# A change to a kernel

A Trainium2 kernel in raw Bass. Each change is traced through the code before it is run; then its result is given, and at the end why.

## The inputs

From the reference program:

~~~python
D_MODEL = 1024
BATCH = 1
SEQ = 2048
DEPTH = 1
DEC_BATCH = 1
DEC_SEQ = 32
PAST_LEN = 2048
CHUNK = 64
POOL_WINDOWS = (2, 4, 8, 16)
N_POOL_GROUPS = 4
POOL_GROUP_DIM = 128
POOL_WIDTH = N_POOL_GROUPS * POOL_GROUP_DIM
POOL_OUT_GROUP = D_MODEL // N_POOL_GROUPS
POOL_BUF = max(POOL_WINDOWS) - 1
N_HEADS = 8
N_KV_HEADS = 2
HEAD_DIM = 64
Q_GROUP = N_HEADS // N_KV_HEADS
ATTN_WIDTH = N_HEADS * HEAD_DIM
KV_WIDTH = N_KV_HEADS * HEAD_DIM
WINDOW = 128
WINDOW_CHUNKS = WINDOW // CHUNK
ROPE_DIM = HEAD_DIM // 4
ROPE_THETA = 500000.0
D_FF = 4 * D_MODEL
RMS_EPS = 1e-6
IN_WIDTH = POOL_WIDTH + ATTN_WIDTH + 2 * KV_WIDTH + 2 * D_MODEL
kernel_name = "hybrid_pool_swa_sink_streaming_step"
_drawn_inputs = setup_inputs
def setup_inputs(seed: int = 0) -> dict:
    key = jax.random.key(seed)
    ks = jax.random.split(key, 20)
    f32 = jnp.float32
    kv_buf = min(WINDOW, PAST_LEN)
    n = lambda k, s, sc: jax.random.normal(k, s, f32) * sc
    return {
        "x_prompt": n(ks[0], (BATCH, SEQ, D_MODEL), 1.0),
        "x_sample": n(ks[1], (DEC_BATCH, DEC_SEQ, D_MODEL), 1.0),
        "cache_k": n(ks[2], (DEPTH, DEC_BATCH, kv_buf, N_KV_HEADS, HEAD_DIM), 1.0),
        "cache_v": n(ks[3], (DEPTH, DEC_BATCH, kv_buf, N_KV_HEADS, HEAD_DIM), 1.0),
        "state_pool": n(ks[4], (DEPTH, DEC_BATCH, POOL_BUF, POOL_WIDTH), 1.0),
        "norm_mix": 1.0 + n(ks[5], (DEPTH, D_MODEL), 0.02),
        "w_in": n(ks[6], (DEPTH, D_MODEL, IN_WIDTH), D_MODEL ** -0.5),
        "sinks": n(ks[7], (DEPTH, N_HEADS), 0.5),
        "w_pool": n(ks[8], (DEPTH, N_POOL_GROUPS, POOL_GROUP_DIM, POOL_OUT_GROUP), POOL_GROUP_DIM ** -0.5),
        "pool_scale": 1.0 + n(ks[9], (DEPTH, D_MODEL), 0.02),
        "w_attn_up": n(ks[10], (DEPTH, ATTN_WIDTH, D_MODEL), ATTN_WIDTH ** -0.5),
        "w_out": n(ks[11], (DEPTH, D_MODEL, D_MODEL), D_MODEL ** -0.5),
        "norm_mlp": 1.0 + n(ks[12], (DEPTH, D_MODEL), 0.02),
        "w_up": n(ks[13], (DEPTH, D_MODEL, D_FF), D_MODEL ** -0.5),
        "w_down": n(ks[14], (DEPTH, D_FF, D_MODEL), D_FF ** -0.5),
        "norm_final": 1.0 + n(ks[15], (D_MODEL,), 0.02),
    }
def setup_inputs(seed=0):
    import zlib
    import numpy as np
    out = dict(_drawn_inputs(seed))
    spreads = {}
    factors = {'sinks': 8.0, 'pool_scale': 6.159, 'norm_mlp': 3.367, 'norm_final': 2.844}
    for name, (base, spread) in spreads.items():
        noise = np.random.default_rng([zlib.crc32(name.encode()), seed]).standard_normal(out[name].shape)
        drawn = base * np.exp(spread * noise) if base else spread * noise
        out[name] = __import__('jax').numpy.asarray(drawn.astype(out[name].dtype))
    for name, factor in factors.items():
        out[name] = (out[name] * factor).astype(out[name].dtype)
    return out
~~~

## The kernel

This version passes the check below. Parts that the changes do not touch are left out, as marked.

~~~python
from contextlib import ExitStack
import numpy as np
import concourse.bass as bass
from concourse import mybir
F32 = mybir.dt.float32
F32R = mybir.dt.float32r
ALU = mybir.AluOpType
ACT = mybir.ActivationFunctionType
AX = mybir.AxisListType.X
P = 128
D = 1024
KD = D // P
SEQ, DEC = 2048, 32
TB = 512
NB = SEQ // TB
# ... lines 16 to 19 left out
NJ = 4
# ... lines 21 to 25 left out
DFF = 4096
NQ = DFF // D
WIDTH = P * KD
CMAX = TB + DEC
XW = 16 + TB
XWMAX = XW + 16 + DEC
KEYS_S = DEC + CH
EPS = 1e-6
SCALE = HD ** -0.5
MASKED = -1e30
ORD = [0, 4, 1, 5, 2, 6, 3, 7]
# ... lines 37 to 42 left out
UNITS = M_MLP + 2 * KD * NQ
AO_WIDTH = (NJ + 1) * P
RAW = 4
K_HALF = TB // 2 + CH
# ... lines 47 to 53 stand in the diff
PHASES = 2 * NQ
# ... lines 55 to 57 left out
TOKENS = PHASES * NT7
RING = 8
# ... lines 60 to 73 left out
        at = 7 * (GATES + m // 2) + 9.2 + 2 * (m % 2)
# ... lines 75 to 80 left out
NM = len(MTOK)
TT = NM + TOKENS
def place_of(key):
    return next(i for i, at in enumerate(KEYS) if at >= key)
ATT_AT = [place_of(31 + 4 * n) for n in range(NC + 2)]
TRANSPOSE_AT = place_of(28)
# ... lines 87 to 93 stand in the diff
SUM_UNITS = [2 * p if p < GATES else 2 * GATES + 4 * (p - GATES) for p in range(NPAIR)]
# ... lines 95 to 100 left out
def build(nc, x0, x123, weights, consts, vectors, tables, state_s, kcache_t, vcache, kold, vold,
          y0, y123, k_new, v_new, p_new, k_old_out, v_old_out, ks_new, vs_new, ps_new):
    with ExitStack() as ctx:
        def sem(name):
            return ctx.enter_context(nc.semaphore(name))
        class Signal:
            def __init__(self, name, items):
                self.sem = sem(name)
                self.count = {item: n + 1 for n, item in enumerate(items)}
        def cols(b):
            return CMAX if b == 0 else TB
        def nchunks(b):
            return NC + 1 if b == 0 else NC
# ... lines 114 to 118 left out
        def place(name, shape, at, dt=F32):
            return nc.alloc_sbuf_tensor_at(name, shape, dt, offset=at)
# ... lines 121 to 125 left out
        xT = own("xT", [P, KD, CMAX])
        at_n, at_m = region(2 * n7_bytes), region(2 * n7_bytes)
        at_w, at_r, at_z = region(RING * 2 * QW * 4), region(RAW * WIDTH * 4), region(2 * 8 * HT * 4)
        rms, acc = own("rms", [P, CMAX]), own("acc", [P, CMAX])
# ... lines 130 to 135 left out
        eps_tile = own("eps", [P, 1])
# ... lines 137 to 142 left out
        midH, midL = place("midH", [P, KD, CMAX], at_m, F32R), place("midL", [P, KD, CMAX], at_m + n_bytes, F32R)
        mid_low = at_m + n_bytes
        m_tail = at_m + 2 * n_bytes
# ... lines 146 to 155 left out
        half_bytes = RING * QW * 4
        wring = place("wring", [P, RING, 2, QW], at_w, F32R)
        wm = place("wm", [P, 2, 2, WIDTH], at_w, F32R)
        xb_0, xb_b = place("xb0", [P, G, XWMAX], at_w + half_bytes), place("xb1", [P, G, XW], at_m)
# ... lines 160 to 176 stand in the diff
        def mix_set(p):
            return x_set if p % 2 else mid_set if p < GATES else att_set
        n_split = len(SPLIT_PHASES) * PAIRS
        sums_d = nc.dram_tensor("weight_sums", [PHASES * PAIRS, P, 4, QW], F32, kind="Internal").ap()
# ... lines 181 to 191 left out
        eps = eps_tile[:, :]
        smax, negm, sinkd, esink, rsum, den, rden = (columns[:, i, :] for i in range(7))
        prod = [ctx.enter_context(nc.psum_tensor(f"prod{i}", [P, 2, 512], F32)) for i in range(2)]
        auxA = ctx.enter_context(nc.psum_tensor("auxA", [P, 2, 512], F32))
        auxB = ctx.enter_context(nc.psum_tensor("auxB", [P, 2, 512], F32))
        def pview(t, b):
            return t[:, 0:2, 0:CMAX // 2] if b == 0 else t[:, 0:1, 0:TB]
        def sview(ap, b):
            return ap[:, 0:cols(b)].rearrange("p (s n) -> p s n", s=2 if b == 0 else 1)
# ... lines 201 to 214 left out
        def mix_b(p):
            return prod[p % 2][:, 1, HT:TB]
        def mix_tiles(p):
            kind, m = WIN[p]
            if kind == "xp":
# ... lines 220 to 225 stand in the diff
        def out_bank(n):
            return prod[n // 2 % 2][:, n % 2, :]
        def z(j, lo, hi, step=1):
            return zt[:, j % 2, lo:hi:step, :]
# ... lines 230 to 240 left out
        set_out = [sem(f"set_out{i}") for i in range(2)]
# ... lines 242 to 249 left out
        later = range(1, NB)
# ... lines 251 to 268 left out
        s_tmp = Signal("qk_copied", [(0, i) for i in range(NJ + 1)])
        s_vn = Signal("v_normed", [(0,)])
        s_q = Signal("rotated", [(b, i) for b in blocks for i in range(5)])
        s_vt = Signal("v_transposed", [(b,) for b in blocks])
        s_vA = Signal("vA_copied", [(b,) for b in blocks])
# ... lines 274 to 283 left out
        s_exp = Signal("exps", chunks)
# ... lines 285 to 293 left out
        s_pp = Signal("pool_up", tiles)
        s_pool = Signal("pool_gated", tiles)
# ... lines 296 to 309 left out
        for b in later:
            gained += [("x", b), ("h", b)]
# ... lines 312 to 318 stand in the diff
        s_m1, s_m5, s_m0, s_m3 = (Signal(f"mix_{n}", wins) for n in ("copied_P1", "copied_P5", "copied_U2", "last_quarter"))
        s_m01, s_m2 = Signal("mix_added_cb", wins), Signal("mix_added_U3", wins)
        ups = [(b, q, j) for b in later for q in range(NQ) for j in range(PAIRS)]
        s_z1, s_z2, s_z0 = (Signal(f"copied_{n}", ups) for n in ("P1", "P5", "U2"))
        s_t2, s_t1 = Signal("z2_added", ups), Signal("z01_added", ups)
        s_y01, s_y2, s_y3 = (Signal(f"relu_{n}", ups) for n in ("z01", "z2", "z3"))
# ... lines 325 to 328 left out
        def wait(eng, signal, *item):
            eng.wait_ge(signal.sem, signal.count[item])
# ... lines 331 to 335 left out
        at, landed, holder = 0, [0] * (2 * RAW), {}
# ... lines 337 to 351 left out
        set_count, landed = {}, [0, 0]
# ... lines 353 to 378 left out
        def wait_plain(eng, n):
            eng.wait_ge(prod_done, M_MLP + n + 1)
        def wait_place(eng, b, i):
            eng.wait_ge(prod_done, UNITS + (b - 1) * TT + i + 1)
        def wait_token(eng, b, t):
# ... lines 384 to 391 stand in the diff
            if (kind, b) == ("x", 0):
                return hT[:, k, :]
            if squares_bank(kind, b):
                return acc if k == 0 else auxA[:, 1, :]
# ... lines 396 to 398 left out
        def _(sp):
# ... lines 400 to 460 left out
            for i in range(RAW, M_MLP):
                load_mixer_unit(i)
                if i == M_OUT + 2:
                    sp.wait_ge(mix_out[1], mix_count(NPAIR - 2))
                    sp.dma_start(xT[:, :, :], x0).then_inc(x_again, 16)
            for n in range(2 * KD * NQ):
                load_plain_unit(n)
                if n == 3:
                    wait(sp, s_h, 0, KD - 1)
                    sp.dma_start(xT[:, :, 0:TB], x123[0, :, :, :]).then_inc(x_in, 16)
            ahead = 0
            for b in later:
                for i in range(-RING if b == 1 else 0, TT):
                    if (b, i) == (1, -RING):
# ... lines 475 to 482 stand in the diff
                    nb, n = (b, i + RING) if i + RING < TT else (b + 1, i + RING - TT)
                    if nb < NB and presplit(n):
                        if i >= 0:
# ... lines 486 to 492 stand in the diff
                        sp.dma_start(xT[:, :, 0:TB], x123[b - 1, :, :, :]).then_inc(x_again, 16)
                    t = i - NM
                    if b + 1 < NB and 0 <= t < NT7 and t % 3 == 2 and t // 3 < KD:
                        k = t // 3
                        if k == 0:
                            wait(sp, s_h, b, KD - 1)
                        sp.dma_start(xT[:, k, 0:TB], x123[b, :, k, :]).then_inc(x_in, 16)
            sp.wait_ge(copy_out, 32)
        @block.tensor
        def _(pe):
# ... lines 503 to 506 left out
            def three(out, b, wslot, off, high, low, k, first, last):
                wh, wl = wslot[:, 0, off:off + P], wslot[:, 1, off:off + P]
                stream(out, b, wh, high[:, k, :], first, False)
                stream(out, b, wh, low[:, k, :], False, False)
                return stream(out, b, wl, high[:, k, :], False, last)
# ... lines 512 to 527 left out
            def mixer_product(i):
                kind, m = MIXER[i]
# ... lines 530 to 542 stand in the diff
                        wait(pe, s_nL, "x", 0, k)
# ... lines 544 to 730 left out
            def plain_down(q):
                for i in range(KD):
# ... lines 733 to 737 left out
                    wslot = wm[:, i % 2]
                    for n, k in enumerate(ORD):
                        if i == 0:
# ... lines 741 to 747 stand in the diff
                j, r = ORDER[k]
                i = NM + ph * NT7 + k
                if kps[0] == 0:
                    weights_here(b, i)
                    if down:
                        if r == 1:
                            wait(pe, s_add, b, q, j - 2, 4) if j >= 2 else wait(pe, s_y3, b, q, j + 2)
# ... lines 755 to 822 left out
        def _(act):
            def copy(out, in_, scale=1.0):
                return nc.scalar.activation(out, in_, ACT.Copy, scale=scale)
# ... lines 826 to 829 left out
            def split_high_plain(n):
                wait_raw(act, "plain", 0, n)
                copy(wm[:, n % 2, 0, :], raw[:, raw_at["plain", 0, n] // 2, :]).then_inc(w_high, 1)
            def split_high_token(b, i):
                wait_raw(act, "tok", b, i)
                w = token_width(i)
                copy(wring[:, ring_slot(b, i), 0, 0:w], rawq[:, raw_at["tok", b, i], 0:w]).then_inc(w_high, 1)
# ... lines 837 to 839 left out
            def square(kind, b, k, src):
                at = norms.index((kind, b))
# ... lines 842 to 847 stand in the diff
                    wait(act, s_acc, kind, b, max(1, k - 2))
                elif at:
                    wait(act, s_acc, *norms[at - 1], KD - 1)
                nc.scalar.activation(sview(squares(kind, b, k), b if kind != "x" or b == 0 else 1),
                                     sview(src[:, tile_at(kind, b, k), :], b if kind != "x" or b == 0 else 1),
# ... lines 853 to 859 stand in the diff
                copy(nH[:, k, 0:cols(b)], src[:, k, 0:cols(b)], gain[:, k:k + 1]).then_inc(s_nH.sem, 1)
            def exps(b, c):
# ... lines 862 to 864 left out
                for i in range(n):
                    at = i % (n // KV) * w
                    nc.scalar.activation(pr[:, c % 2, i * w:(i + 1) * w], auxA[:, i * KV // n, at:at + w], ACT.Exp,
                                         bias=negm[:, i:i + 1], scale=SCALE, accum_out=rsum[:, i:i + 1])
# ... lines 869 to 881 left out
            def attention(b, n):
# ... lines 883 to 886 left out
                if 0 <= n < nchunks(b):
                    exps(b, n)
            def copy_v(b):
                wait(act, s_vt, b)
# ... lines 891 to 897 stand in the diff
                    wait(act, s_vA, b)
                if b == 0:
                    act.dma_start(ks_new, kT[:, 2 * K_HALF:]).then_inc(kv_out, 16)
                    act.dma_start(vs_new, vS[0:DEC, :]).then_inc(kv_out, 16)
                if b == NB - 1:
# ... lines 903 to 929 left out
            def gain(kind, b, m):
                j = m % PAIRS
                src, by = (xT, g_mix) if kind == "x" else (hT, g_mlp)
                if kind == "x":
                    wait(act, s_xr, b, m)
                    if b > 1 and m in (0, 1):
                        wait(act, s_L2, b - 1, NQ - 1, m + 2)
# ... lines 937 to 939 left out
                if m < PAIRS and j >= 2:
                    wait(act, s_gL5, kind, b, j - 2)
                to = z(j, 0, 2) if m < PAIRS else z(j, 3, 7, 3)
                copy(to, halves(src[:, m, 0:TB]), by[:, m:m + 1]).then_inc(s_g.sem, 1)
# ... lines 944 to 953 stand in the diff
                wait(act, s_MS, p)
# ... lines 955 to 958 left out
                copy(high[:, :, :], s_[:, 0:3, :]).then_inc(s_MH.sem, 1)
# ... lines 960 to 966 left out
            def step_0(i):
                kind, m = MIXER[i]
                if i == 1:
                    root("x", 0)
                wait_product(act, i)
                if i + 2 < M_MLP:
                    split_high(i + 2)
# ... lines 974 to 982 stand in the diff
                    nc.scalar.activation(gate, gate, ACT.Tanh, scale=0.5).then_inc(s_gp.sem, 1)
                if kind == "ga":
                    wait(act, s_gz, 0, "ga", m)
                    gate = work[:, m % 2, :]
# ... lines 987 to 989 left out
                if kind == "out":
                    wait(act, s_h, 0, m)
                    gained_high("h", 0, m)
                    square("h", 0, m, hT)
                if i == 6:
                    copy_v(0)
                attention(0, i - ATT0)
                if i - 1 in SUM_UNITS:
                    mix_sums_high(SUM_UNITS.index(i - 1))
                if i - 2 in SUM_UNITS:
                    mix_sums_out(SUM_UNITS.index(i - 2))
                if i in (8, 12, 16, 20):
                    pooled_high(0, (8, 12, 16, 20).index(i))
# ... lines 1003 to 1006 left out
            def win_step(b, p, r):
                kind, m = WIN[p]
                first, second = mix_tiles(p)
                if r == 1:
                    if kind == "gp":
                        act.wait_ge(y_out[m // 2], 16 * b)
                    elif p == 0:
                        wait(act, s_gL5, "x", b, 2)
# ... lines 1015 to 1021 stand in the diff
                    elif p > GATES:
                        wait(act, s_gat, b, m - 3)
                    copy(first[:, HT:TB], mix_a(p)).then_inc(s_m1.sem, 1)
                if r == 5:
                    copy(second[:, 0:HT], mix_c(p)).then_inc(s_m5.sem, 1)
                if r == 6:
                    copy(first[:, 0:HT], mix_a(p)).then_inc(s_m0.sem, 1)
# ... lines 1029 to 1044 left out
            def mixer_step(b, i):
# ... lines 1046 to 1059 left out
                if i == 4:
                    root("f", b - 1)
                if i in Y_AT:
                    store_y(b - 1, Y_AT.index(i))
                if i == TRANSPOSE_AT:
                    copy_v(b)
                if i in ATT_AT:
                    attention(b, ATT_AT.index(i))
                if i in POOLED_AT:
                    pooled_high(b, POOLED_AT.index(i))
                if i == CARRY_AT and b == NB - 1:
                    store_carry(b)
            def sums_high(p):
# ... lines 1073 to 1075 left out
                if split:
                    copy(high[:, :, :], s_[:, 0:3, :]).then_inc(s_SH.sem, 1)
# ... lines 1078 to 1089 left out
            def sums_step(n):
                last = PHASES * PAIRS - 1
# ... lines 1092 to 1102 left out
            def plain_up(q):
                for i in range(KD):
# ... lines 1105 to 1111 left out
                    if q == 0 and i >= 4:
# ... lines 1113 to 1115 left out
                        square("x", 1, 2 * i - 7, xT)
                    sums_step(n)
            def plain_down(q):
                for i in range(KD):
# ... lines 1120 to 1129 stand in the diff
                        if 2 <= i <= 5:
# ... lines 1131 to 1135 left out
                        copy(hT[:, m, :], hT[:, m, :], g_fin[:, m:m + 1]).then_inc(s_fg.sem, 1)
# ... lines 1137 to 1166 left out
            def up_step(b, q, k):
# ... lines 1168 to 1188 left out
                    copy_u2(b, q, 3)
# ... lines 1190 to 1195 stand in the diff
                    square_z2(b, q, 0)
# ... lines 1197 to 1223 left out
            def final_square(b, n):
# ... lines 1225 to 1227 left out
                if b + 1 < NB:
                    wait(act, s_sq, "f", b, n)
                    copy(hT[:, m, 0:TB], hT[:, m, 0:TB], g_fin[:, m:m + 1]).then_inc(s_fg.sem, 1)
            def down_step(b, q, k):
                weights_ahead(b, NM + (2 * q + 1) * NT7 + k)
                if q == 0 and b + 1 < NB and k % 3 == 2 and k // 3 < KD:
                    if k == 2:
                        act.wait_ge(x_in, 16 + 128 * b)
                    square("x", b + 1, k // 3, xT)
# ... lines 1237 to 1245 stand in the diff
                        if k in (at + 1, at + 2):
# ... lines 1247 to 1259 left out
            for b in blocks:
                if b == 0:
                    for i in range(M_MLP):
                        step_0(i)
                    root("h", 0)
                    sums_high(0)
# ... lines 1266 to 1272 stand in the diff
                for i in range(NM):
# ... lines 1274 to 1290 left out
        def _(dve):
# ... lines 1292 to 1303 left out
            def split_low_plain(n):
                dve.wait_ge(w_high, split_no["plain", 0, n])
                low(wm[:, n % 2, 1, :], raw[:, raw_at["plain", 0, n] // 2, :], wm[:, n % 2, 0, :]).then_inc(w_low, 1)
# ... lines 1307 to 1313 left out
            def add_square(kind, b, k):
# ... lines 1315 to 1330 stand in the diff
                    ins.then_inc(s_r.sem, 1)
            def gained_low(kind, b, k):
                src, gain = (xT, g_mix) if kind == "x" else (hT, g_mlp)
                wait(dve, s_nH, kind, b, k)
                n = cols(b)
                stt(out=nL[:, k, 0:n], in0=src[:, k, 0:n], scalar=gain[:, k:k + 1], in1=f(nH[:, k, 0:n]),
                    op0=ALU.mult, op1=ALU.subtract).then_inc(s_nL.sem, 1)
            def scale_angles():
                dve.wait_ge(rope_in, 32)
                wait(dve, s_r, "x", 0)
                tt(rope_0[:, :, :], rope_0[:, :, :], rms[:, :].unsqueeze(1).to_broadcast([P, 2, CMAX]), ALU.mult).then_inc(s_tab.sem, 1)
            def final(b, k):
                stt(out=hT[:, k, 0:cols(b)], in0=hT[:, k, 0:cols(b)], scalar=g_fin[:, k:k + 1],
                    in1=acc[:, 0:cols(b)], op0=ALU.mult, op1=ALU.mult).then_inc(s_y.sem, 1)
            def rotate(b, i):
# ... lines 1346 to 1352 stand in the diff
                else:
                    p = i // 2
                    q, partner = mix_tiles(p)[i % 2], zm[:, 4, :]
                    if i == 0:
                        dve.wait_ge(rope_in, 32 + 16 * b)
                    if i % 2:
                        wait(dve, s_m2, b, p)
                        wait(dve, s_m3, b, p)
                    else:
                        wait(dve, s_m01, b, p)
                link(nc.vector.stream_shuffle(partner[:, 0:n], q[:, 0:n], PARTNERS))
                tt(partner[:, 0:n], partner[:, 0:n], rope[:, 1, 0:n], ALU.mult)
                link(tt(q[:, 0:n], q[:, 0:n], rope[:, 0, 0:n], ALU.mult))
                if i == NJ:
                    by_chunk = lambda ap: ap[:, 0:TB].rearrange("p (t s n) -> p t s n", s=2, n=CH)
                    ins = tt(k_chunks, by_chunk(q), by_chunk(partner), ALU.add)
                    if b == 0:
                        ins = tt(kT[:, 2 * K_HALF:], q[:, TB:CMAX], partner[:, TB:CMAX], ALU.add)
                else:
                    by_chunk = lambda ap: ap[:, 0:TB].rearrange("p (c n) -> p c n", c=NC)
                    qC = by_block(b, qC_0, qC_b)
                    ins = tt(qC[:, :, i, :], by_chunk(q), by_chunk(partner), ALU.add)
                    if b == 0:
                        ins = tt(qS[:, i, :], q[:, TB:CMAX], partner[:, TB:CMAX], ALU.add)
                ins.then_inc(s_q.sem, 1)
                wait(dve, s_q, b, i)
# ... lines 1379 to 1406 left out
            def xp_out(m):
# ... lines 1408 to 1410 left out
                tt(to[:, XWMAX - DEC:XWMAX], src[:, 1, 240:272], rms[:, TB:CMAX], ALU.mult).then_inc(s_xb.sem, 1)
            def scale_gate(m, to):
                tt(sview(to, 0), pview(prod[m % 2], 0), sview(rms, 0), ALU.mult).then_inc(s_gz.sem, 1)
            def gate_pool(b, m):
                if b == 0:
# ... lines 1416 to 1422 stand in the diff
                wait(dve, s_ga, b, m)
                t = work[:, m % 2, :] if b == 0 else gate_tile(m)
                up = pview(prod[m % 2], 0) if b == 0 else auxA[:, m % 2:m % 2 + 1, :]
                stt(out=sview(t, b), in0=sview(t, b), scalar=1.0, in1=up, op0=ALU.add, op1=ALU.mult).then_inc(s_gat.sem, 1)
                wait(dve, s_gat, b, m)
                wait(dve, s_pool, b, m)
                stt(out=hT[:, m, 0:n], in0=hT[:, m, 0:n], scalar=p_scale[:, m:m + 1], in1=t[:, 0:n],
                    op0=ALU.mult, op1=ALU.add).then_inc(s_mrg.sem, 1)
            def merged_low(b, m):
                n = cols(b)
                wait(dve, s_mH, b, m)
                stt(out=midL[:, m, 0:n], in0=hT[:, m, 0:n], scalar=0.5, in1=f(midH[:, m, 0:n]),
                    op0=ALU.mult, op1=ALU.subtract).then_inc(s_mL.sem, 1)
            def copy_v(b):
                wait(dve, s_vA, b)
                if b > 0:
                    link(nc.vector.tensor_copy(vB[CH:P, 0, :], vB[CH:P, NT, :]))
                nc.vector.tensor_copy(vB[0:CH, 0:NT, :], vA[0:CH, :, :])
# ... lines 1441 to 1461 stand in the diff
                s_, high, low_ = mix_set(p)
                wait(dve, s_MH, p)
                low(low_[:, :, :], s_[:, 0:3, :], high[:, :, :]).then_inc(s_ML.sem, 1)
            def step_0(i):
                kind, m = MIXER[i]
                if kind == "ao":
# ... lines 1468 to 1474 stand in the diff
                if kind == "gp":
# ... lines 1476 to 1496 left out
                if i == 0:
# ... lines 1498 to 1505 stand in the diff
                    mix_sums_low(SUM_UNITS.index(i - 1))
            def win_step(b, p, r):
                first, second = mix_tiles(p)
                if r == 3:
                    wait(dve, s_m1, b, p)
                    wait(dve, s_m0, b, p)
                    tt(first, first, prod[p % 2][:, 1, :], ALU.add).then_inc(s_m01.sem, 1)
# ... lines 1513 to 1566 left out
            def plain_up(q):
                for i in range(KD):
# ... lines 1569 to 1579 left out
                    low(midL[:, m, :], y, midH[:, m, :]).then_inc(hid_low, 1)
# ... lines 1581 to 1584 left out
            def plain_down(q):
                for i in range(KD):
                    m, n = ORD[i], 16 * q + KD + i
# ... lines 1588 to 1602 stand in the diff
                            add_square("f", 0, i)
                    sums_low(n)
            def add_cb(b, q, j):
                wait(dve, s_z0, b, q, j)
                tt(z(j, 0, 2), z(j, 0, 2), banks_cb(j), ALU.add).then_inc(s_t1.sem, 1)
            def relu_z01(b, q, j):
                wait(dve, s_t1, b, q, j)
                stt(out=z(j, 0, 2), in0=z(j, 0, 2), scalar=0.0, in1=halves(rms[:, 0:TB]), op0=ALU.max,
                    op1=ALU.mult).then_inc(s_y01.sem, 1)
# ... lines 1612 to 1709 left out
            def add_product(b, q, j, r):
                m = j if r in (1, 6, 3) else j + PAIRS
                h = hT[:, m, 0:TB] if r == 3 else hT[:, m, HT:TB] if r in (1, 4) else hT[:, m, 0:HT]
                if r == 3:
                    wait(dve, s_add, b, q, j, 6)
                    tt(halves(h), halves(h), banks_cb(j), ALU.add).then_inc(s_add.sem, 1)
                else:
                    tt(h, h, bank_c(j) if r == 5 else bank_a(j), ALU.add).then_inc(s_add.sem, 1)
            def down_step(b, q, k):
                j, r = ORDER[k]
                if r != 2:
                    add_product(b, q, j, r)
# ... lines 1722 to 1737 stand in the diff
                for n, at in ((1, 11), (2, 15), (3, 17), (4, 23), (5, 25), (6, 27), (7, 27)):
# ... lines 1739 to 1773 left out
        def _(pool):
# ... lines 1775 to 1786 left out
            def sum_weights(p):
                wait_raw(pool, "plain", 0, 2 * p)
                wait_raw(pool, "plain", 0, 2 * p + 1)
                if p >= 2:
                    pool.wait_ge(set_out[p % 2], set_count[p - 2])
                sums(mlp_sets[p % 2][0], raw_at["plain", 0, 2 * p] // 2, raw_at["plain", 0, 2 * p + 1] // 2, s_S)
# ... lines 1793 to 1804 left out
            def pooling(b, g):
                w = XWMAX if b == 0 else XW
                x, diff, sq = by_block(b, xb_0, xb_b)[:, g, :], by_block(b, diff_0, diff_b), by_block(b, sq_0, sq_b)
                if b == 0:
# ... lines 1809 to 1814 stand in the diff
                    else:
# ... lines 1816 to 1821 left out
                nc.gpsimd.tensor_copy(carry[:, g, :], x[:, XW - 16:XW]).then_inc(s_carry.sem, 1)
# ... lines 1823 to 1830 left out
                tt(diff[:, 16:w], diff[:, 16:w], x[:, 16:w], ALU.subtract).then_inc(s_p.sem, 1)
            def pooled_low(b, g):
# ... lines 1833 to 1835 left out
                ins = tt(midL[:, POOLED + g, 0:TB], diff[:, 16:XW], f(midH[:, POOLED + g, 0:TB]), ALU.subtract)
                if b == 0:
                    ins = tt(midL[:, POOLED + g, TB:CMAX], diff[:, XWMAX - DEC:XWMAX], f(midH[:, POOLED + g, TB:CMAX]), ALU.subtract)
# ... lines 1839 to 1845 stand in the diff
            link(nc.gpsimd.memset(k_before, 0.0))
# ... lines 1847 to 1856 left out
                sum_mix_weights(2 * g + 5)
# ... lines 1858 to 1868 stand in the diff
                    n = cols(b - 1)
                    wait(pool, s_fg, b - 1, k)
                    tt(hT[:, k, 0:n], hT[:, k, 0:n], acc[:, 0:n], ALU.mult).then_inc(s_y.sem, 1)
                for g in range(G):
                    pooling(b, g)
                    pooled_low(b, g)
# ... lines 1875 to 1880 stand in the diff
    consts = np.concatenate([eye, np.tile(head.reshape(1, -1), (P, 1))], axis=1)
# ... lines 1882 to 1887 left out
    for at in range(0, P, half):
# ... lines 1889 to 1892 left out
def unit_layout(w_in, w_pool, w_attn_up, w_out, w_up, w_down):
# ... lines 1894 to 1896 left out
    def cols(at):
        return np.arange(at, at + P)
# ... lines 1899 to 1914 left out
    for kind, m in MIXER:
# ... lines 1916 to 1968 left out
~~~

## The check

Each version is built for the chip and then run in the instruction-level simulator with its race detector on. The run must end, and the outputs must be finite and agree with the reference within bounds. A version can fail by a data race, a semaphore race, a deadlock, NaN or inf, wrong values, a read of memory that it has not written, or a refusal by the build. The simulator fills memory that was never written with NaN and refuses most reads of bytes that still belong to an earlier tile.

## Change 1, to the kernel above

~~~diff
--- before.py
+++ after.py
@@ -47,7 +47,9 @@
 ROT = HD // 4
 PARTNERS = [(p + ROT // 2) % ROT if p < ROT else p for p in range(32)]
 POOLED = KD - G
-ATT0 = 7
+ATT0 = 8
+Q_TILE = (0, 1, 3, 4)
+ROTATE_0 = (2, 3, 5, 6, 7)
 HT = TB // 2
 QW = 4 * P
 PAIRS = 4
@@ -87,7 +89,7 @@
 ROTATE_AT = [place_of(key) for key in (7, 13, 15, 20, 23)]
 POOLED_AT = [place_of(key) for key in (33, 40, 49, 58)]
 Y_AT = [place_of(key) for key in (13, 17, 21, 25)]
-GAIN_AT = (13, 16, 19, 22)
+GAIN_AT = (6, 10, 14, 19)
 CARRY_AT = place_of(72)
 RELOAD_AT = place_of(75)
 MERGED_AT = {m: MTOK.index(("att", m)) for m in range(KD)}
@@ -160,17 +162,17 @@
         diff_0, diff_b = place("diff0", [P, XWMAX], at_w + half_bytes + 16 * XWMAX), place("diff1", [P, XW], mid_low)
         raw = place("raw", [P, RAW, WIDTH], at_r)
         rawq = place("rawq", [P, 2 * RAW, QW], at_r)
-        work = place("work", [P, 3, CMAX], at_z)
-        sq_0, sq_b = place("sq0", [P, 2, XWMAX], at_z + 12 * CMAX), place("sq1", [P, 2, XW], at_z + 20 * TB)
+        work = place("work", [P, 5, CMAX], at_z)
+        sq_0, sq_b = place("sq0", [P, 2, XWMAX], at_z + 20 * CMAX), place("sq1", [P, 2, XW], at_z + 20 * TB)
         zt = place("zt", [P, 2, 8, HT], at_z)
-        zm = place("zm", [P, 5, TB], at_z)
+        zm = place("zm", [P, 7, TB], at_z)
         def by_block(b, first, later_place):
             return first if b == 0 else later_place
         def sum_set(name, at, at_high):
             return (place(f"{name}_s", [P, 4, QW], at), place(f"{name}_h", [P, 3, QW], at_high, F32R),
                     place(f"{name}_l", [P, 3, QW], at, F32R))
-        mlp_sets = [sum_set("set0", m_tail, m_tail + 16 * QW),
-                    sum_set("set1", at_w + half_bytes, at_w + half_bytes + 16 * QW)]
+        mlp_sets = [sum_set("set0", at_w + half_bytes, at_w + half_bytes + 16 * QW),
+                    sum_set("set1", m_tail, m_tail + 16 * QW)]
         sq_f = place("sqf", [P, 2, CMAX], m_tail + 28 * QW)
         x_set = sum_set("setx", at_x, at_x + 16 * QW)
         mid_set, att_set = sum_set("setm", at_m, mid_low), sum_set("seta", n_tail + 8 * CMAX, n_tail + 24 * CMAX)
@@ -220,6 +222,8 @@
                 return xb_b[:, m, 16:XW], xb_b[:, m + 1, 16:XW]
             if kind == "gp":
                 return hT[:, m, 0:TB], hT[:, m + 1, 0:TB]
+            if p == 2:
+                return zm[:, 5, :], zm[:, 6, :]
             return zm[:, p % 2 * 2, :], zm[:, p % 2 * 2 + 1, :]
         def gate_tile(m):
             return mix_tiles(GATES + m // 2)[m % 2]
@@ -312,7 +316,11 @@
         gain_pairs = [(*n, j) for n in gained for j in range(PAIRS)]
         s_xr = Signal("x_normed", [(b, m) for b in later for m in ORD])
         s_g = Signal("gained", [(*n, m) for n in gained for m in ORD])
-        s_gT1, s_gT3, s_gT2, s_gT4 = (Signal(f"gained_{n}", gain_pairs) for n in ("T1", "T3", "T2", "T4"))
+        h_pairs, x_pairs = [("h", b, j) for b in later for j in range(PAIRS)], [("x", b, j) for b in later for j in range(PAIRS)]
+        h_T1, h_T3, h_T4 = (Signal(f"h_{n}", h_pairs) for n in ("T1", "T3", "T4"))
+        x_T1, x_T3, x_T4 = (Signal(f"x_{n}", x_pairs) for n in ("T1", "T3", "T4"))
+        T1_of, T3_of, T4_of = {"h": h_T1, "x": x_T1}, {"h": h_T3, "x": x_T3}, {"h": h_T4, "x": x_T4}
+        s_gT2 = Signal("gained_T2", gain_pairs)
         s_gH2, s_gL2, s_gH5, s_gL5 = (Signal(f"gained_{n}", gain_pairs) for n in (
             "first_high", "first_low", "rest_high", "rest_low"))
         wins = [(b, p) for b in later for p in range(NPAIR)]
@@ -384,8 +392,8 @@
             wait_place(eng, b, NM + t)
         def hid(q, i):
             return 8 * q + i + 1
-        def inverse(kind):
-            return acc if kind == "f" else rms
+        def inverse(kind, b):
+            return acc if kind == "f" or (kind == "x" and b > 0) else rms
         def squares_bank(kind, b):
             return (kind == "h" and b > 0) or (kind == "x" and b > 1) or (kind == "f" and b > 0)
         def squares(kind, b, k):
@@ -475,8 +483,7 @@
                         for p in (NPAIR - 2, NPAIR - 1):
                             sp.wait_ge(mix_out[p % 2], mix_count(p))
                     if (b, i) == (1, 4 - RING):
-                        for s in range(2):
-                            sp.wait_ge(set_out[s], set_count[PHASES * PAIRS - 2 + s])
+                        sp.wait_ge(set_out[0], set_count[PHASES * PAIRS - 2])
                     for at in raw_tokens(b, ahead - (b - 1) * TT, i + 14):
                         load_raw_token(*at)
                     ahead = max(ahead, (b - 1) * TT + i + 14)
@@ -486,7 +493,11 @@
                             wait_place(sp, b, i)
                         load_split_token(nb, n)
                     if i == 0:
-                        wait_plain(sp, 2 * KD * NQ - 1) if b == 1 else wait_place(sp, b - 1, TT - 1)
+                        if b == 1:
+                            wait_plain(sp, 2 * KD * NQ - 1)
+                            sp.wait_ge(set_out[1], set_count[PHASES * PAIRS - 1])
+                        else:
+                            wait_place(sp, b - 1, TT - 1)
                         sp.dma_start(rope_b[:, :, :], tables[:, :, b * TB:(b + 1) * TB]).then_inc(rope_in, 16)
                     if i == RELOAD_AT:
                         wait(sp, s_pv, b, NC - 1)
@@ -530,13 +541,14 @@
                 wait_split_low(pe, "mix", 0, i)
                 high, low, nk = {"ao": (attH, attL, NJ), "out": (midH, midL, KD)}.get(kind, (nH, nL, KD))
                 if kind == "ao":
-                    if m == 0:
+                    if m < 2:
                         wait(pe, s_aL, 0, nchunks(0) - 1)
+                        wait(pe, s_exp, 0, nchunks(0) - 1)
                     else:
-                        wait(pe, s_pool, 0, m - 1)
+                        wait(pe, s_pool, 0, m - 2)
                     g = m // 2
                     wait(pe, s_pL, 0, g)
-                    three(auxB, 0, wm[:, i % 2], NJ * P, midH, midL, POOLED + g, True, True).then_inc(s_pp.sem, 1)
+                    three(auxA if m % 2 else auxB, 0, wm[:, i % 2], NJ * P, midH, midL, POOLED + g, True, True).then_inc(s_pp.sem, 1)
                 wait_read(i)
                 def before(k):
                     if i == 0:
@@ -741,7 +753,7 @@
                             pe.wait_ge(hid_low, hid(q, n))
                         ins = three(prod[i % 2], 0, wslot, k * P, midH, midL, k, n == 0, n == KD - 1)
                     ins.then_inc(prod_done, 1)
-                    if (q, i) == (NQ - 1, 0):
+                    if (q, i) == (0, 0):
                         sum_squares("x", 1)
             def token(b, ph, k, kps):
                 q, down = divmod(ph, 2)
@@ -842,6 +854,8 @@
                 if squares_bank(kind, b):
                     if k == 0:
                         wait(act, s_sum, *norms[at - 1])
+                        if kind == "f" and b + 1 < NB:
+                            wait(act, s_xr, b + 1, ORD[KD - 1])
                     if k >= 2:
                         wait(act, s_acc, kind, b, k - 1)
                 elif at and k >= 2:
@@ -853,7 +867,7 @@
                                      ACT.Square).then_inc(s_sq.sem, 1)
             def root(kind, b):
                 wait(act, s_sum, kind, b)
-                nc.scalar.activation(sview(inverse(kind), b), pview(auxA, b), ACT.Sqrt, bias=eps,
+                nc.scalar.activation(sview(inverse(kind, b), b), pview(auxA, b), ACT.Sqrt, bias=eps,
                                      scale=1.0 / D).then_inc(s_root.sem, 1)
             def gained_high(kind, b, k):
                 src, gain = (xT, g_mix) if kind == "x" else (hT, g_mlp)
@@ -891,7 +905,7 @@
                 if b == 0:
                     copy(vS[0:DEC, :], auxA[0:DEC, 0, 0:P])
                 if b == 1:
-                    act.wait_ge(set_out[0], set_count[PHASES * PAIRS - 2])
+                    act.wait_ge(set_out[1], set_count[PHASES * PAIRS - 1])
                 copy(vA[:, :, :], auxA[:, 1, :].rearrange("p (t f) -> p t f", t=NT)).then_inc(s_vA.sem, 1)
                 if b in (0, NB - 1):
                     wait(act, s_q, b, NJ)
@@ -944,10 +958,10 @@
             def gain_high(kind, b, m):
                 j = m % PAIRS
                 if m < PAIRS:
-                    wait(act, s_gT1, kind, b, j)
+                    wait(act, T1_of[kind], kind, b, j)
                     copy(n7H[:, 0:2, j, :], z(j, 1, 3)).then_inc(s_gH2.sem, 1)
                 else:
-                    wait(act, s_gT4, kind, b, j)
+                    wait(act, T4_of[kind], kind, b, j)
                     copy(n7H[:, 2:7, j, :], z(j, 3, 8)).then_inc(s_gH5.sem, 1)
             def mix_sums_high(p):
                 s_, high, _ = mix_set(p)
@@ -974,9 +988,9 @@
                 else:
                     split_high_plain(i + 2 - M_MLP)
                 if kind == "qkv" and m <= NJ:
-                    if m >= 2:
-                        wait(act, s_q, 0, m - 2)
-                    copy(sview(work[:, m % 2, :], 0), pview(prod[i % 2], 0)).then_inc(s_tmp.sem, 1)
+                    if m == NJ:
+                        wait(act, s_q, 0, 0)
+                    copy(sview(work[:, Q_TILE[m % NJ], :], 0), pview(prod[i % 2], 0)).then_inc(s_tmp.sem, 1)
                 if kind == "gp":
                     wait(act, s_gz, 0, "gp", m)
                     gate = hT[:, m, :]
@@ -1015,7 +1029,7 @@
                     elif p == 1:
                         wait(act, s_gL5, "x", b, 3)
                     elif p == 2:
-                        wait(act, s_q, b, 1)
+                        wait(act, s_gL5, "x", b, 3)
                     elif p in (GATES, GATES + 1):
                         wait(act, s_q, b, NJ)
                         wait(act, s_vA, b)
@@ -1120,10 +1134,10 @@
                     n = 16 * q + KD + i
                     wait_plain(act, n)
                     plain_split_ahead(n + 2)
+                    if (q, i) == (0, 1):
+                        root("x", 1)
                     if q == NQ - 1:
                         m = ORD[i]
-                        if i == 0:
-                            root("x", 1)
                         if 3 <= i <= 6:
                             gain_high("x", 1, i - 3)
                             gain_high("x", 1, i + 1)
@@ -1190,6 +1204,8 @@
                 weights_ahead(b, NM + 2 * q * NT7 + k)
                 if q == 0 and k == 3:
                     root("h", b)
+                if q == 1 and k == 7 and b + 1 < NB:
+                    root("x", b + 1)
                 if k == 9:
                     square_z01(b, q, 0)
                 if k == 11:
@@ -1237,9 +1253,6 @@
                 if q < NQ - 1:
                     return
                 if b + 1 < NB:
-                    if k == 0:
-                        wait(act, s_y3, b, q, 3)
-                        root("x", b + 1)
                     for j, at in enumerate(GAIN_AT):
                         if k in (at, at + 1):
                             gain("x", b + 1, j + PAIRS * (k - at))
@@ -1266,7 +1279,7 @@
                     for q in range(NQ):
                         plain_up(q)
                         plain_down(q)
-                    act.wait_ge(set_out[1], set_count[PHASES * PAIRS - 1])
+                    act.wait_ge(set_out[0], set_count[PHASES * PAIRS - 2])
                     for at in raw_tokens(1, 4, RING):
                         split_high_token(*at)
                     continue
@@ -1315,16 +1328,18 @@
                 wait(dve, s_sq, kind, b, k)
                 n = cols(b)
                 if k == 1:
+                    if (kind, b) == ("f", 0):
+                        wait(dve, s_xr, 1, ORD[KD - 1])
                     tt(acc[:, 0:n], squares(kind, b, 0)[:, 0:n], squares(kind, b, 1)[:, 0:n], ALU.add).then_inc(s_acc.sem, 1)
                 elif k > 1:
                     wait(dve, s_acc, kind, b, k - 1)
                     tt(acc[:, 0:n], acc[:, 0:n], squares(kind, b, k)[:, 0:n], ALU.add).then_inc(s_acc.sem, 1)
             def invert(kind, b):
-                r = inverse(kind)[:, 0:cols(b)]
+                r = inverse(kind, b)[:, 0:cols(b)]
                 wait(dve, s_root, kind, b)
                 nc.vector.reciprocal(r, r).then_inc(s_r.sem, 1)
             def invert_part(kind, b, part):
-                r = inverse(kind)[:, part * P:(part + 1) * P]
+                r = inverse(kind, b)[:, part * P:(part + 1) * P]
                 wait(dve, s_root, kind, b)
                 ins = nc.vector.reciprocal(r, r)
                 if part == NT - 1:
@@ -1346,7 +1361,7 @@
                 n = cols(b)
                 rope = by_block(b, rope_0, rope_b)
                 if b == 0:
-                    q, partner = work[:, i % 2, :], work[:, 2, :]
+                    q, partner = work[:, Q_TILE[i % NJ], :], work[:, 2, :]
                     if i == 0:
                         wait(dve, s_tab, 0)
                     wait(dve, s_tmp, 0, i)
@@ -1416,7 +1431,7 @@
                     wait(dve, s_pp, b, m)
                 wait(dve, s_gp, b, m)
                 h = sview(hT[:, m, :], b)
-                up = pview(auxB, 0) if b == 0 else auxB[:, m % 2:m % 2 + 1, :]
+                up = pview(auxA if m % 2 else auxB, 0) if b == 0 else auxB[:, m % 2:m % 2 + 1, :]
                 stt(out=h, in0=h, scalar=1.0, in1=up, op0=ALU.add, op1=ALU.mult).then_inc(s_pool.sem, 1)
             def merge(b, m):
                 n = cols(b)
@@ -1441,21 +1456,23 @@
                 nc.vector.tensor_copy(vB[CH:P, 1:NT + 1, :], vA[CH:P, :, :]).then_inc(s_vB.sem, 1)
             def gain_first(kind, b, j):
                 wait(dve, s_g, kind, b, j)
-                tt(z(j, 2, 3), z(j, 1, 2), z(j, 0, 1), ALU.subtract).then_inc(s_gT1.sem, 1)
+                tt(z(j, 2, 3), z(j, 1, 2), z(j, 0, 1), ALU.subtract).then_inc(h_T1.sem, 1)
             def gain_rest(kind, b, j):
                 wait(dve, s_g, kind, b, j + PAIRS)
-                tt(z(j, 4, 5), z(j, 3, 4), z(j, 0, 1), ALU.subtract).then_inc(s_gT3.sem, 1)
-                wait(dve, s_gT3, kind, b, j)
+                tt(z(j, 4, 5), z(j, 3, 4), z(j, 0, 1), ALU.subtract).then_inc(h_T3.sem, 1)
+                gain_second(kind, b, j)
+                wait(dve, s_gT2, kind, b, j)
+                tt(z(j, 7, 8), z(j, 6, 7), z(j, 5, 6), ALU.add).then_inc(h_T4.sem, 1)
+            def gain_second(kind, b, j):
+                wait(dve, T3_of[kind], kind, b, j)
                 stt(out=z(j, 5, 6), in0=z(j, 4, 5), scalar=-1.0, in1=z(j, 1, 2), op0=ALU.mult,
                     op1=ALU.subtract).then_inc(s_gT2.sem, 1)
-                wait(dve, s_gT2, kind, b, j)
-                tt(z(j, 7, 8), z(j, 6, 7), z(j, 5, 6), ALU.add).then_inc(s_gT4.sem, 1)
             def gain_first_low(kind, b, j):
-                wait(dve, s_gT1, kind, b, j)
+                wait(dve, T1_of[kind], kind, b, j)
                 wait(dve, s_gH2, kind, b, j)
                 low(n7L[:, 0:2, j, :], z(j, 1, 3), n7H[:, 0:2, j, :]).then_inc(s_gL2.sem, 1)
             def gain_rest_low(kind, b, j):
-                wait(dve, s_gT4, kind, b, j)
+                wait(dve, T4_of[kind], kind, b, j)
                 wait(dve, s_gH5, kind, b, j)
                 low(n7L[:, 2:7, j, :], z(j, 3, 8), n7H[:, 2:7, j, :]).then_inc(s_gL5.sem, 1)
             def mix_sums_low(p):
@@ -1468,7 +1485,8 @@
                     gate_pool(0, m)
                 wait_product(dve, i)
                 if i == NJ + 1:
-                    v = work[:, m % 2, :]
+                    v = work[:, 1, :]
+                    wait(dve, s_q, 0, 1)
                     tt(sview(v, 0), pview(prod[i % 2], 0), sview(rms, 0), ALU.mult).then_inc(s_vn.sem, 1)
                 if kind == "xp":
                     xp_out(m)
@@ -1498,8 +1516,8 @@
                     invert("x", 0)
                 if i == 1:
                     scale_angles()
-                if 1 <= i <= 5:
-                    rotate(0, i - 1)
+                if i in ROTATE_0:
+                    rotate(0, ROTATE_0.index(i))
                 if 0 <= i - ATT0 < nchunks(0):
                     norm_probs(0, i - ATT0)
                 if i - 1 in SUM_UNITS:
@@ -1588,15 +1606,14 @@
                     wait_plain(dve, n)
                     tt(sview(hT[:, m, :], 0), sview(hT[:, m, :], 0), pview(prod[i % 2], 0), ALU.add).then_inc(down_added, 1)
                     plain_split_ahead(n + 2)
+                    if (q, i) == (0, 2):
+                        invert("x", 1)
                     if q == NQ - 1:
-                        if i == 0:
-                            invert("x", 1)
                         if 3 <= i <= 6:
                             gain_first_low("x", 1, i - 3)
                             gain_rest_low("x", 1, i - 3)
                         if 2 <= i <= 5:
-                            gain_first("x", 1, i - 2)
-                            gain_rest("x", 1, i - 2)
+                            gain_second("x", 1, i - 2)
                         if i >= 2:
                             add_square("f", 0, i - 1)
                         if i == KD - 1:
@@ -1722,16 +1739,14 @@
                 weights_ahead(b, NM + (2 * q + 1) * NT7 + k)
                 if q == 0 and b + 1 < NB and k % 3 == 0 and 1 < k // 3 <= KD:
                     add_square("x", b + 1, k // 3 - 1)
+                if q == 1 and b + 1 < NB and k in (8, 12, 16, 20):
+                    invert_part("x", b + 1, k // 4 - 2)
                 if q < NQ - 1:
                     return
                 if b + 1 < NB:
-                    if k in (6, 7, 8, 9):
-                        invert_part("x", b + 1, k - 6)
                     for j, at in enumerate(GAIN_AT):
-                        if k == at:
-                            gain_first("x", b + 1, j)
                         if k == at + 1:
-                            gain_rest("x", b + 1, j)
+                            gain_second("x", b + 1, j)
                             gain_first_low("x", b + 1, j)
                         if k == at + 2:
                             gain_rest_low("x", b + 1, j)
@@ -1809,6 +1824,9 @@
                     wait(pool, s_xb, 0, g)
                 else:
                     p = WIN.index(("xp", g // 2 * 2))
+                    if g == 0:
+                        wait(pool, s_q, b, NJ)
+                        wait(pool, s_vt, b)
                     if g % 2:
                         wait(pool, s_m2, b, p)
                         wait(pool, s_m3, b, p)
@@ -1839,7 +1857,14 @@
                 ins.then_inc(s_pL.sem, 1)
             def norm_x(b, m):
                 wait(pool, s_r, "x", b)
-                tt(xT[:, m, 0:TB], xT[:, m, 0:TB], rms[:, 0:TB], ALU.mult).then_inc(s_xr.sem, 1)
+                tt(xT[:, m, 0:TB], xT[:, m, 0:TB], acc[:, 0:TB], ALU.mult).then_inc(s_xr.sem, 1)
+            def gain_sums(b, j):
+                wait(pool, s_g, "x", b, j)
+                tt(z(j, 2, 3), z(j, 1, 2), z(j, 0, 1), ALU.subtract).then_inc(x_T1.sem, 1)
+                wait(pool, s_g, "x", b, j + PAIRS)
+                tt(z(j, 4, 5), z(j, 3, 4), z(j, 0, 1), ALU.subtract).then_inc(x_T3.sem, 1)
+                wait(pool, s_gT2, "x", b, j)
+                tt(z(j, 7, 8), z(j, 6, 7), z(j, 5, 6), ALU.add).then_inc(x_T4.sem, 1)
             chain = [0]
             link(nc.gpsimd.memset(ones[:, :], 1.0))
             link(nc.gpsimd.memset(eps, EPS))
@@ -1858,11 +1883,16 @@
             sum_mix_weights(NPAIR - 1)
             wait_product(pool, M_OUT - 1)
             pool.wait_ge(kv_out, 32)
-            for p in range(PHASES * PAIRS):
+            last = PHASES * PAIRS - 1
+            for p in range(last):
                 sum_weights(p)
-                if p >= PHASES * PAIRS - 4 and p < PHASES * PAIRS - 2:
-                    for m in ORD[0:4] if p % 2 == 0 else ORD[4:8]:
-                        norm_x(1, m)
+                if KD <= p < 2 * KD:
+                    norm_x(1, ORD[p - KD])
+            gain_sums(1, 0)
+            gain_sums(1, 1)
+            sum_weights(last)
+            gain_sums(1, 2)
+            gain_sums(1, 3)
             for b in later:
                 wait(pool, s_r, "f", b - 1)
                 for k in range(KD):
@@ -1875,6 +1905,8 @@
                 if b + 1 < NB:
                     for m in ORD:
                         norm_x(b + 1, m)
+                    for j in range(PAIRS):
+                        gain_sums(b + 1, j)
 def constants():
     eye = np.eye(P, dtype=np.float32)
     head = np.stack([1.0 / np.minimum(np.arange(16) + 1, 2 ** (g + 1)) for g in range(G)]).astype(np.float32)
~~~

### Trace

1. The hunks, in order.
 - Constants: `ATT0` 7→8; `Q_TILE` and `ROTATE_0 = (2, 3, 5, 6, 7)` are new; `GAIN_AT` moves earlier.
 - Layout: `work` has 5 rows, `zm` 7, `sq_0` moves, and `mlp_sets` swap places. Pair 2's tiles become `zm` rows 5 and 6.
 - Signals: T1, T3 and T4 split into h (VectorE) and x (GpSimd).
 - `inverse` gives `acc` for x with b > 0; f squares get waits on `s_xr`.
 - SP: the `set_out` waits are divided.
 - PE: odd `ao` products go to `auxA`; the x sum moves to `(0, 0)`.
 - ACT: `set_out` waits swapped, q copies into `Q_TILE`, p == 2 waits `s_gL5`, the x roots move earlier.
 - VectorE: v goes to `work[:, 1]`; block-0 rotations follow `ROTATE_0`; `gain_second` is split out; the x inversion moves earlier.
 - GpSimd: `gain_sums` is new, `norm_x` moves, and `pooling` gains two waits.

2. Space in the z region. It holds 2·8·256·4 = 16384 bytes. `work` takes 5·544·4 = 10880 and `sq_0` starts there, taking 2·576·4 = 4608, so it ends at 15488. `zm` ends at 14336 and `sq_b` at 10240 + 4224 = 14464. All fit.

3. Do `zm` rows 5 and 6 (10240 to 14336) collide with `sq_b`? GpSimd at g == 0 runs `wait(pool, s_q, b, NJ)` and `wait(pool, s_vt, b)`, covering the last reads of K and V. Their writer, ACT at p == 2, runs `wait(act, s_gL5, "x", b, 3)`, the last read of odd `z`. Those lines close it.

4. Set swap. Pairs 0..31 alternate; pair 30 is the last in set 0 (now in the upper `wring` half) and pair 31 the last in set 1 (`m_tail`). ACT waits `set_out[0], set_count[30]` before the split into ring slots 4 to 7, and `set_out[1], set_count[31]` before `vA`. SP waits the latter before `rope_b`. The names match the places.

5. `acc` as the x inverse. For x,1, `root` waits `s_sum`, so the PE has finished reading the old sum. `norm_x` reads `acc`; f,0 rewrites it at k == 1 only after `wait(dve, s_xr, 1, ORD[KD - 1])`. For later blocks ACT waits `s_xr, b + 1` before square 0 of f. Closed by those two waits.

6. `gain_sums`. T1, T3 and T4 for x have one incrementing engine, GpSimd; T2 stays with VectorE. For pair 2 in `z(0)`, ACT has waited `s_gL5` of pair 0 before `s_g`, so slots 2, 4 and 7 are free by then. In the plain phase VectorE at i = 2 waits T3 of pair 0, which follows `sum_weights(30)`; its raws 60 and 61 need splits 56 and 57, issued at n = 54 and 55. The exact step storing pair 28 is left out, but `sums_high(0)` before step 0 suggests it comes early enough. The token x sum's place on the PE is also left out.

7. `ao` in `auxA`. For m < 2 the PE waits the last `s_aL` and `s_exp`; after that, `wait(pe, s_pool, 0, m - 2)` protects the same tile. Only scores and v used `auxA` before, and their readers are covered.

8. Block-0 tiles. m = 0, 1, 2, 3 take rows 0, 1, 3, 4. K (m = 4) takes row 0 after `wait(act, s_q, 0, 0)`, posted by VectorE at step 2. v takes row 1 at step 5 after `wait(dve, s_q, 0, 1)`, posted at step 3. No overwrite.

9. Who else waits for K? ACT's step 6 still has `if i == 6: copy_v(0)`, untouched by the diff. Inside it, for b in `(0, NB - 1)`, stands `wait(act, s_q, b, NJ)`, that is `s_q` for (0, 4). The old `if 1 <= i <= 5: rotate(0, i - 1)` posted it in VectorE step 5. Now `ROTATE_0.index(7)` is 4, so VectorE posts it in step 7. Can VectorE reach that point while ACT stands in step 6?

10. VectorE step 7 by hand. `wait_product(dve, 7)` needs unit 7's weights: ACT's `split_high(7)` is in its step 5, and the low half belongs to VectorE step 5. `prod[1]` was released by the read of v in step 5. Product 7 can therefore complete, and this wait does not stop it.

11. Next comes the low split. Its lines in `step_0` are left out, but its index can be derived. ACT's step i calls `split_high(i + 2)`, and for the last two units `split_high_plain(i + 2 - M_MLP)`, covering plain units 0 and 1. VectorE's plain loop starts with `plain_split_ahead(n + 2)`, that is unit 2 at n = 0, so its mixer steps must have covered plain 0 and 1, which points to unit i + 2 in step i. The two halves of `wm[:, i % 2]` also fall free after product i.

12. Where in the step? Up to `if kind == "gp":` all lines are printed, and from `if i == 0:` to the closing `mix_sums_low` as well. No split stands in either part, so inside `step_0` it can only lie in the gap before the rotations. The printed `split_low_plain` begins with `dve.wait_ge(w_high, ...)`; the mixer form must likewise read the high part ACT wrote.

13. The cycle. VectorE step 7 waits for the high part of unit 9, which ACT issues in step 7. ACT is in step 6 at `wait(act, s_q, 0, NJ)`. That needs `rotate(0, 4)`, which lies behind the split in VectorE step 7. The Trainium skill's overview says each engine has its own instruction stream and synchronizes through semaphores; neither stream passes its wait. ACT's step 6 did issue `split_high(8)` before `copy_v`, but unit 9 is one further.

14. Did the old order have this? There (0, 4) was posted in VectorE step 5 behind the split of unit 7, whose high part ACT issued in step 5, before step 6. The rotation's move by two steps, with `copy_v` left at 6, closes the loop.

15. Weighing. Layout, set swap, `acc` and the split signals close on printed waits. The cycle in step 13 is independent of timing and would be met in block 0, ahead of all the later changes. The remaining doubt is the unprinted placement of the low split, such as in the caller after `step_0`. The forecast is a deadlock between ACT step 6 and VectorE step 7.

Verdict before the run: it deadlocks (chance of passing: 17 in 100).

### Result

The version deadlocked.

~~~text
DeadlockException: Deadlock detected!
simulate(): machine quiescent with 15 timeline(s) still parked — deadlock:
  Core 0: DVE waits for ACT, ACT waits for DVE.
  Core 0: DVE is stuck at I-28274 (TensorTensor, kernel.py:1312): w_high (Sem121) is 9 and must be >= 10. ACT I-23001 (Activation, kernel.py:837) would add 1, but comes 6 instructions after I-22992, where ACT is stuck; 840 more instructions wo
~~~

## Trying a fix

Step 13 found this fault. DVE, at I-28274, reads `w_high` as 9 and needs 10: units 0 to 8 are there, unit 9 is missing. ACT I-23001 would supply it, behind the blocked I-22992. The message is cut at "wo". Only the cache stores need rotated K, so only they move.

~~~diff
--- before.py
+++ after.py
@@ -908,10 +908,7 @@
                     act.wait_ge(set_out[1], set_count[PHASES * PAIRS - 1])
                 copy(vA[:, :, :], auxA[:, 1, :].rearrange("p (t f) -> p t f", t=NT)).then_inc(s_vA.sem, 1)
-                if b in (0, NB - 1):
+                if b == NB - 1:
                     wait(act, s_q, b, NJ)
                     wait(act, s_vA, b)
-                if b == 0:
-                    act.dma_start(ks_new, kT[:, 2 * K_HALF:]).then_inc(kv_out, 16)
-                    act.dma_start(vs_new, vS[0:DEC, :]).then_inc(kv_out, 16)
                 if b == NB - 1:
                     act.dma_start(k_new, k_halves[:, :, TB // 2 - CH:TB // 2]).then_inc(kv_out, 16)
@@ -1009,4 +1006,9 @@
                     copy_v(0)
                 attention(0, i - ATT0)
+                if i == 7:
+                    wait(act, s_q, 0, NJ)
+                    wait(act, s_vA, 0)
+                    act.dma_start(ks_new, kT[:, 2 * K_HALF:]).then_inc(kv_out, 16)
+                    act.dma_start(vs_new, vS[0:DEC, :]).then_inc(kv_out, 16)
                 if i - 1 in SUM_UNITS:
                     mix_sums_high(SUM_UNITS.index(i - 1))
~~~

ACT copies V in step 6 as before and passes on. In step 7 it calls `split_high(9)` before it waits for K, so VectorE can finish its low split and post `s_q` for (0, 4). Both stores and their total of 32 on `kv_out` remain, so the later wait still counts. No buffer moves. The remaining risk is a later fault in the swapped sets, `acc` or `gain_sums`, which the deadlock hid. Chance of passing: 76 in 100.

The patched version passed the check.

The run confirms that the cycle is gone and that no later fault shows in this check, chip not run. The patch cures the fault and keeps all of the change; the two stores are issued one step later. "Only the cache stores need rotated K" is too wide: in `copy_v(0)`, `ks_new` reads `kT`, but `vs_new` reads `vS` and waits along with it, and the attention scores need K too.

## Why change 1 failed

The rule is that two in-order streams must not each wait on an increment that stands behind the other's wait. It comes from the code and the message; the Trainium skill's page on debugging hangs lists unsatisfiable semaphore waits as a cause. Before the change, K was rotated behind a split whose high half ScalarE had issued before its step 6. A chip would hang too (not run).

The trace in hindsight. The forecast was right, and step 13 decided it.

Step 7 is false in "Only scores and v used `auxA` before": `root` also reads `pview(auxA, b)`, so the sum of squares of x for block 0 was there as well. Its reader, `root("x", 0)`, runs at step 1, so the step's conclusion stands.

Steps 11 and 12 inferred the low split's unit and place from left-out lines. The two results together settle that doubt: VectorE is stuck in a TensorTensor that waits for the tenth count of `w_high`, the high part of unit 9, and the run ends once ACT issues that part before it waits for K. The message as printed does not name the semaphore on which ACT is stuck; that it is `s_q` follows from the code and from the patch. Steps 6 and 15 also rested partly on left-out lines; the patched version passes, so no fault shows there in this check.

To carry over. When a producer is moved to a later step in a software pipeline of in-order engines, list every wait on its semaphore, including waits inside unchanged helpers, and check that nothing the producer needs is issued behind such a wait.
